# A change to a kernel

A Trainium2 kernel in raw Bass. Each change is traced through the code before it is run; then its result is given, and at the end why.

## The inputs

From the reference program:

~~~python
D_MODEL = 2048
BATCH = 1
SEQ = 256
DEPTH = 2
DEC_BATCH = 8
DEC_SEQ = 8
PAST_LEN = 2048
PAGE_SIZE = 128
N_META = 16
N_EVEN = (DEPTH + 1) // 2
N_ODD = DEPTH // 2
D_A = D_MODEL // 2
H_A = 8
BS_A = D_A // H_A
CONV_A = 4
C_RG = 8.0
D_B = D_MODEL // 2
H_B = 8
DK_B = D_B // H_B
DV_B = D_B // H_B
CHUNK_B = 64
LB_FLOOR = 1e-30
D_C = D_MODEL // 2
GROUP_C = 16
G_C = D_C // GROUP_C
P_C = 64
D_FF = ((8 * D_MODEL // 3 + 127) // 128) * 128
CONV_F = 3
EPS = 1e-6
EVEN_SPLITS = (D_A, D_A, D_B, D_B, D_B, D_B)
EVEN_SPLIT_IDX = tuple(int(v) for v in np.cumsum(EVEN_SPLITS)[:-1])
kernel_name = "hybrid_rglru_hgrn2_s5_convffn_step"
F32 = jnp.float32
~~~

The reference program's inputs, by name, type and shape:

~~~text
x_prompt: float32 [1, 256, 2048]
x_sample: float32 [8, 8, 2048]
state_a_conv: float32 [1, 8, 3, 1024]
state_a_h: float32 [1, 8, 1024]
state_b_S: float32 [1, 8, 8, 128, 128]
state_c_re: float32 [1, 8, 64, 64]
state_c_im: float32 [1, 8, 64, 64]
state_ffn_conv: float32 [2, 8, 2, 5504]
meta_tokens: float32 [16, 2048]
g_mix: float32 [2, 2048]
w_in_e: float32 [1, 2048, 6144]
conv_a_w: float32 [1, 4, 1024]
conv_a_b: float32 [1, 1024]
w_ra: float32 [1, 8, 128, 128]
b_ra: float32 [1, 8, 128]
w_ia: float32 [1, 8, 128, 128]
b_ia: float32 [1, 8, 128]
lam_a: float32 [1, 1024]
lb_logits: float32 [1, 1024]
gn_b: float32 [1, 1024]
w_out_e: float32 [1, 2048, 2048]
w_in_c: float32 [1, 2048, 1024]
lam_re: float32 [1, 64, 64]
lam_im: float32 [1, 64, 64]
log_dt: float32 [1, 64]
bmat_re: float32 [1, 64, 64, 16]
bmat_im: float32 [1, 64, 64, 16]
cmat_re: float32 [1, 64, 16, 64]
cmat_im: float32 [1, 64, 16, 64]
d_skip: float32 [1, 1024]
w_glu_v: float32 [1, 1024, 2048]
w_glu_g: float32 [1, 1024, 2048]
g_ffn: float32 [2, 2048]
w_up: float32 [2, 2048, 5504]
w_gate: float32 [2, 2048, 5504]
conv_f_w: float32 [2, 3, 5504]
conv_f_b: float32 [2, 5504]
w_down: float32 [2, 5504, 2048]
g_final: float32 [2048]
~~~

## The kernel

This version passes the check below. Parts that the changes do not touch are left out, as marked.

~~~python
import numpy as np
import concourse.bass as bass
from concourse import mybir
from contextlib import ExitStack
F32 = mybir.dt.float32
F32R = mybir.dt.float32r
U32 = mybir.dt.uint32
ALU = mybir.AluOpType
ACT = mybir.ActivationFunctionType
ds = bass.ds
P = 128
D = 2048
DC = D // P
META, SEQ = 16, 256
TP = META + SEQ
NS, LS = 8, 8
T = TP + NS * LS
DA = D // 2
HEADS = DA // P
FFC = 43
DFF = FFC * P
EPS = 1e-6
# ... lines 23 to 29 left out
CH = 16
STEP = 4
BLK = 1 + CH + NS
# ... lines 33 to 36 left out
LEVELS = (0, 1, 2, 4, 8, 16, 32, 64, 128, 256)
SUB = 32
# ... lines 39 to 48 left out
YS_RING, SPREAD_RING = 3, 3
# ... lines 50 to 63 left out
        self.eng, self.sem, self.base, self.k, self.i, self.per = eng, sem, 0, 0, None, 0
    def then(self, ins):
        ins.then_inc(self.sem, 1)
        self.k += 1
        if self.i is None:
            self.eng.wait_ge(self.sem, self.base + self.k)
        else:
            self.eng.wait_ge(self.sem, self.i * self.per + (self.base + self.k))
# ... lines 72 to 99 left out
def plan():
    out, t, g = {}, 0, 0
    rows = [("head", HEADS, 12, 6, 3), ("wout", 8, 4, 2, 2)]
# ... lines 103 to 122 left out
STORES_A = len(conv_row_parts(216, 24)) + 2
STORES_F = len(conv_row_parts(774, 86))
STORES_C = 4
def build(nc, a, o):
    PH, _ = plan()
    ctx = ExitStack()
    with ctx:
        def sb(name, shape, dt=F32):
            return ctx.enter_context(nc.sbuf_tensor(name, shape, dt))
        def sem(name):
            return ctx.enter_context(nc.semaphore(name))
        X = sb("X", [P, DC, T])
# ... lines 135 to 138 left out
        ident = sb("ident", [P, P])
        ones = sb("ones", [P, P])
        masks = sb("masks", [P, 4])
        rs = sb("rs", [P, T])
        ssq = sb("ssq", [P, T])
# ... lines 144 to 155 left out
        act, at_h = place("act", [P, 16, 2, T], 0, F32R)
        h, at_u = place("h", [P, DC, 2, T], at_h, F32R)
        def union(at, *items):
            out = []
            for name, shape in items:
                t, at = place(name, shape, at)
                out.append(t)
            return out
        xin, rows = union(at_u, ("xin", [P, 3, D]), ("rows", [P, 9, P]))
# ... lines 165 to 189 left out
        xs, CT4, SC, fin5 = union(at_h, ("xs", [P, 2, PAIRS, XW]), ("CT4", [P, 8, 2, P]), ("SC", [P, PCH, 2, PAIRS]),
                                  ("fin5", [P, 1 + NS, 2, PAIRS]))
        io5o, = union(4 * 16 * P * STEP, ("io5o", [2 * PAIRS, 9, P]))
        U5, K5 = union(at_u, ("U5", [P, 8, STEP * XW]), ("K5", [P, STEP, 8, 2 * C5]))
        sp5, = union(at_u, ("sp5", [P, SPREAD_RING, 2, QUARTER, 4, CH]))
        sq5, = union(at_u + 4 * 8 * STEP * XW, ("sq5", [P, 2, QUARTER, 3, CH]))
        bp, bq = union(at_u + 4 * 8 * STEP * XW, ("bp", [P, PAIRS, C5]), ("bq", [P, PAIRS, C5]))
        A64 = ncva.rearrange("p s r c -> p (s r c)")[:, 0:3 * PAIRS].rearrange("p (k q) -> p k q", k=3)
        at_f = at_u + 18080
        CT1, CT2, C0, B2, AP5, eye5 = union(
            at_f, ("CT1", [P, 8, 2, P]), ("CT2", [P, 8, 2, P]), ("C0", [P, 2, PAIRS, C5]), ("B2", [P, 2, PAIRS, C5]),
            ("AP5", [P, 3, len(POWERS), PAIRS]), ("eye5", [P, C5]))
        C4, = union(at_f + 4 * (16 * P * 2 + 2 * PAIRS * C5), ("C4", [P, 2, PAIRS, C5]))
        skip5, = union(at_u + 4 * (8 * STEP * XW + STEP * 8 * 2 * C5), ("skip5", [P, 8, C5]))
        tw5, = union(at_u + 11424, ("tw5", [P, 2, PAIRS]))
        r5, CN, io5, Bn = union(at_f, ("r5", [PAIRS, 16, P]), ("CN", [P, 2, 8, P5]), ("io5", [2 * PAIRS, NS, P]),
                                ("Bn", [P, 2, PAIRS, C5]))
# ... lines 207 to 213 stand in the diff
        BA = (bank[3], bank[4])
        BM = (bank[5], bank[6])
        BO = bank[7]
# ... lines 217 to 230 left out
        dchain, pchain = sem("dchain"), sem("pchain")
# ... lines 232 to 237 left out
        out_dma = sem("out_dma")
# ... lines 239 to 257 left out
        scan5, kconv, quarters, fourth, carried, ends5, spread5, fin_made, fs_t, fs_c, y_made, y5g = (
            sem(n) for n in ("scan5", "kconv", "quarters", "fourth", "carried", "ends5", "spread5", "fin_made", "fs_t", "fs_c", "y_made", "y5g"))
        gsig = sem("gsig")
# ... lines 261 to 267 stand in the diff
            [(a["g_mix"].rearrange("l (c p) -> (l c) p", p=P), 32), (a["g_ffn"].rearrange("l (c p) -> (l c) p", p=P), 32),
             (flat(a["g_final"]), 16)],
            *[[(a["conv_f_w"].rearrange("l k (c p) -> (l k c) p", p=P)[86 * q:86 * q + 86], 86)] for q in range(3)],
# ... lines 271 to 277 left out
        def x_columns(eng, g):
            xp, xsm = a["x_prompt"][0], a["x_sample"].rearrange("s t d -> (s t) d")
            cols = slice(g * (D // 4), (g + 1) * (D // 4))
            for t, r0, r1, src in ((0, 0, META, a["meta_tokens"]), (0, META, P, xp[0:P - META]), (1, 0, P, xp[P - META:2 * P - META]),
                                   (2, 0, META, xp[2 * P - META:SEQ]), (2, META, META + NS * LS, xsm)):
                eng.dma_start(xin[r0:r1, t, cols], src[:, cols]).then_inc(x_in[g], 16)
        def one(t, c):
            return t[:, ds(c, 1), :].rearrange("p a t -> p (a t)")
# ... lines 286 to 289 left out
        def dcol(name, i, k=0):
            return prm[:, ds(i + (COL[name] + k), 1)]
        def padded(t, start, pitch):
            return t[:, start:start + NS * pitch].rearrange("p (s w) -> p s w", w=pitch)
        def samples(t):
            return t[:, TP:T].rearrange("p (s w) -> p s w", w=LS)
# ... lines 296 to 300 left out
        def level_cols(h):
            return T if h <= 4 else TP if h == 8 else TP - CH
# ... lines 303 to 305 left out
        def halves_of(t, h, half):
            return t.rearrange("p (b two w) -> p b two w", two=2, w=h)[:, :, half, :]
        EM_AT = {1: 0, 2: 168, 4: 252, 8: 294, 16: 311, 32: 319, 64: 323}
# ... lines 309 to 315 stand in the diff
            return prompt[:, :, 1:4, :], prompt[:, :, 0, :], t[:, TP:T].rearrange("p (s b e) -> p e b s", b=LS // STEP, e=STEP)
        def blocked(t):
            steps = t.rearrange("p (e x) -> p e x", e=STEP)
            late = steps[:, :, 0:3 * BLK].rearrange("p e (i x) -> p e i x", x=BLK)
            return (late[:, :, :, 0:PCH], steps[:, :, 3 * BLK:3 * BLK + PCH],
# ... lines 321 to 325 left out
        def times_power(eng, st, src, k, r, first, second, planes, j0=0, j1=8):
            q = slice(4 * j0, 4 * j1)
            eng.tensor_tensor(first, src[:, r, q], power(k, 1)[:, q], ALU.mult)
            st.then(eng.tensor_tensor(second, src[:, 1 - r, q], power(k, planes[r])[:, q], ALU.mult))
        def into_blocks(eng, first, second, plane):
            for g in range(2):
                rowsl = slice(g * P5, (g + 1) * P5)
                to = plane.rearrange("p j (q g c) -> p j q g c", q=4, g=2)[rowsl, :, :, g, :]
# ... lines 334 to 345 left out
        def _(e):
            e.dma_start(ident[:], a["c_ident"]).then_inc(consts_in, 16)
# ... lines 348 to 356 left out
            for j in range(12):
                load(ph, 0, j, a["w_in_e"][0], 8 * (j % 2), 8, columns[j // 2])
                if j == RING - 1:
                    e.dma_start(masks[:], a["c_masks"]).then_inc(rows_in, 16)
                    for q, sets in enumerate(rowsets):
                        r = 0
                        for src, n in sets if q else ():
                            e.dma_start(rows[r:r + n, q, :], src).then_inc(rows_in, 16)
# ... lines 365 to 373 left out
            def ffn(l):
                for p, (f0, n) in enumerate(PARTS):
# ... lines 376 to 378 left out
                    with e.Fori(0, 8) as i:
                        for j in range(4):
                            k0, kn = halves(n)[j // 2]
                            load(PH[f"down{l}{p}"], i, j, a["w_down"][l], f0 + k0, kn, i * (2 * P) + j % 2 * P)
# ... lines 383 to 385 left out
                    load(PH["win"], i, j, a["w_in_c"][0], 8 * (j % 2), 8, i * (2 * P) + (j // 2) * P)
            with e.Fori(0, 8) as i:
# ... lines 388 to 400 stand in the diff
            def round_tile(ph, i, j):
                e.wait_ge(landed[j % RING], (ph.slot_use(i, j) + 1) * 16)
                e.wait_ge(used, ph.tile(i, j) + 1 + RING)
                sc.activation(wh[:, j % RING, :], raw[:, j % RING, :], ACT.Copy).then_inc(rounded, 1)
            def hi_of_x(ph, i, r, g, c):
                e.wait_ge(evac, ph.group(i, r) + 1 + BANK_CREDIT)
                sc.activation(part(h, c, 0), one(X, c), ACT.Copy, scale=prm[:, ds(c + g, 1)]).then_inc(h_hi, 1)
            def norm_root(n):
                e.wait_ge(ms_inv, n + 1)
                sc.activation(rs[:], rs[:], ACT.Sqrt).then_inc(rstd, 1)
            r = 0
            for src, n in rowsets[0]:
                e.dma_start(rows[r:r + n, 0, :], src).then_inc(gains_in, 16)
                r += n
            x_columns(e, 1)
            def row_columns(q):
# ... lines 417 to 419 left out
                sc.activation(prm[:, c0:c0 + w], RB[q % 4][:, 0:w], ACT.Copy).then_inc(rows_c, 1)
            def round_first(j):
                e.wait_ge(landed[j], 16)
                sc.activation(wh[:, j, :], raw[:, j, :], ACT.Copy).then_inc(rounded, 1)
            row_columns(0)
            e.wait_ge(rows_c, 1)
            for g in range(4):
                for c in range(4 * g, 4 * g + 4):
                    e.wait_ge(x_t, c + 1)
                    sc.activation(h[:, c, 0, :], XB[c % 6][:, 0:T], ACT.Copy, scale=col("g_mix", c)).then_inc(h_hi, 1)
# ... lines 430 to 432 left out
                for t, n in enumerate((P, P, T - 2 * P)):
                    ins = sc.activation(sqj[0:n, t, g, :], xin[0:n, t, g * (D // 4):(g + 1) * (D // 4)], ACT.Square,
                                        accum_out=tsq[0:n, t, g:g + 1])
# ... lines 436 to 447 left out
            def head(i, ended):
                n = i + 1
                for j in range(12):
# ... lines 451 to 455 left out
                    if j == 1:
                        e.wait_ge(evac, ph.group(i, 0) + 1 + BANK_CREDIT)
                        sc.activation(FM[:], FZ[:], ACT.Sigmoid).then_inc(sg, 1)
                        sc.activation(K[:, 0:T], FZ[:], ACT.Sigmoid, scale=-1.0).then_inc(sk, 1)
# ... lines 460 to 463 left out
                    if j == 8:
# ... lines 465 to 473 left out
                        sc.activation(TV[0:80, 2, :], BO[0:80, 256:384], ACT.Copy).then_inc(tv_copied, 1)
# ... lines 475 to 477 left out
                    if j == 10:
# ... lines 479 to 482 left out
                        sc.activation(AA[:], RT[:], ACT.Exp, scale=tiny[:, 0, ds(i, 1)]).then_inc(aa, 1)
                        sc.activation(CT[:, 0:T], RT[:], ACT.Tanh, scale=tiny[:, 0, ds(i, 1)]).then_inc(th, 1)
                    if j == 11:
                        e.wait_ge(t_in, n)
                        sc.activation(RT[:], RT[:], ACT.Sqrt, scale=-1.0).then_inc(mu, 1)
                        e.wait_ge(past_read, n)
                        sc.activation(OT[:], BO[:, 0:P], ACT.Copy).then_inc(past_copied_out, 1)
            def keys_taken(i):
                e.wait_ge(kt, i + 1)
                sc.activation(TK[:, 0:2, :], BM[0][:, 0:256].rearrange("p (a n) -> p a n", a=2), ACT.Copy)
                sc.activation(TK[0:80, 2, :], BM[0][0:80, 256:384], ACT.Copy).then_inc(tk_copied, 1)
# ... lines 494 to 496 left out
            def states_stored(i):
                e.wait_ge(s_done, i * NS + 2 * NS)
                e.wait_ge(sr_copied, i + 1)
                e.dma_start(o["p_b_S"][0, 0, ds(i, 1)].rearrange("a k v -> k (a v)"), SR[:]).then_inc(s_out, 16)
                e.dma_start(o["s_b_S"][0, :, ds(i, 1)].rearrange("s a k v -> k s (a v)"), SS[:]).then_inc(s_out, 16)
            def output_taken(i):
                e.wait_ge(inter, i + 2)
                sc.activation(OB[:], BO[:, 0:T], ACT.Copy)
                sc.activation(W[:], BO[:, 0:T], ACT.Square).then_inc(oo, 1)
            def end_of(i, j):
# ... lines 507 to 510 left out
                if j == 1:
                    e.wait_ge(u_ready, i * 3 + 3)
                    e.wait_ge(s_out, i * 32 + 16)
                    sc.activation(SR[:], BA[0][:, 0:P], ACT.Copy).then_inc(sr_copied, 1)
                if j == 2:
                    e.wait_ge(oa, n)
                    sc.activation(part(act, i * 2, 0), HH[:], ACT.Copy).then_inc(act_hi, 1)
                if j == 5:
                    e.wait_ge(oinv, n)
                    sc.activation(SB[:], SB[:], ACT.Sqrt).then_inc(osq, 1)
                if j == 6:
                    e.wait_ge(ob, n)
                    sc.activation(part(act, i * 2 + 1, 0), OB[:], ACT.Copy).then_inc(act_hi, 1)
# ... lines 524 to 548 left out
            def store_rows(src, parts, dst_p, dst_s):
                for q, r0, n, whose, to in parts:
                    dst = dst_p if whose == "p" else dst_s
                    e.dma_start(dst[to:to + n], src[r0:r0 + n, q, :]).then_inc(out_dma, 16)
            def past_copied(l, qs):
                for q in qs:
                    w = min(P, 688 - q * P)
                    e.wait_ge(sf_t, l * 6 + q + 1)
                    sc.activation(SF.rearrange("p a f -> p (a f)")[:, q * P:q * P + w], TB[q % 4][:, 0:w], ACT.Copy).then_inc(sf_c, 1)
            def last_copied(l, qs):
                for q in qs:
                    w = min(P, 774 - q * P)
                    e.wait_ge(nc_t, 3 + l * 7 + q + 1)
                    sc.activation(orow[0:w, q, :], TB[q % 4][0:w, 0:P], ACT.Copy).then_inc(nc_c, 1)
            with e.Fori(2, 4) as i:
                wout(i)
            for q in range(3):
                w = (P, 216 - P, 72)[q]
                e.wait_ge(nc_t, q + 1)
                sc.activation(orow[0:w, q, :], TB[q][0:w, 0:P], ACT.Copy).then_inc(nc_c, 1)
# ... lines 569 to 571 left out
            e.dma_start(o["p_a_h"][0].rearrange("s (c p) -> (s c) p", p=P), orow[0:8, 2, :]).then_inc(out_dma, 16)
            e.dma_start(o["s_a_h"][0].rearrange("s (c p) -> (s c) p", p=P), orow[8:72, 2, :]).then_inc(out_dma, 16)
            wout(4)
            past_copied(0, range(0, 4))
            wout(5)
# ... lines 577 to 583 stand in the diff
                    e.wait_ge(y_t, i * 2 + (r + 1))
# ... lines 585 to 592 stand in the diff
                    cc = l * FFC + f0
                    def up(i, first=False):
                        for j in range(4):
# ... lines 596 to 598 left out
                            if j == 1:
                                e.wait_ge(up_in, i + (cc + 1))
                                sc.activation(CV[:, 0:UPW - 2], UP[:, 2:UPW], ACT.Identity,
                                              scale=dcol("conv_f_w", i, (l * 3 + 2) * FFC + f0),
# ... lines 603 to 606 left out
                            if j == 3:
                                e.wait_ge(prod, i + (cc + 1))
                                sc.activation(part(act, i, 0), AC[:], ACT.Copy).then_inc(act_hi, 1)
                    if p == 0:
                        up(0, True)
                    with e.Fori(int(p == 0), n) as i:
# ... lines 613 to 625 stand in the diff
                        for i in range(5):
                            down(i)
                        with e.Fori(5, ph.bodies) as i:
                            down(i)
                        continue
                    if last:
                        down(0)
                        with e.Fori(1, 4) as i:
                            down(i)
                        e.wait_ge(out_dma, 16 * (STORES_A if l == 0 else STORES_A + STORES_F + STORES_C))
                        last_copied(l, range(0, 4))
                        down(4)
                        last_copied(l, range(4, 7))
# ... lines 639 to 645 stand in the diff
            def poles(b, j):
                if (b, j) == (0, 1):
                    e.wait_ge(a5v, 1)
# ... lines 649 to 652 left out
                if (b, j) == (0, 3):
                    e.wait_ge(a5v, 3)
                    sc.activation(r5[:, 10, :], r5[:, 9, :], ACT.Sin)
                    sc.activation(r5[:, 11, :], r5[:, 9, :], ACT.Sin, scale=0.5).then_inc(a5a, 1)
                if (b, j) == (4, 0):
                    e.wait_ge(t5, 2)
                    for r in range(2):
                        for hb in range(2):
                            for g in range(2):
                                rowsl = slice(g * P5, (g + 1) * P5)
                                src = bank[3 + 2 * r + hb][rowsl].rearrange("p (q g c) -> p q g c", g=2, c=C5)[:, :, g, :]
                                sc.activation(C0[rowsl, r, 16 * hb:16 * hb + 16, :], src, ACT.Copy)
                    e.wait_ge(t5, 3)
                    sc.activation(st5.rearrange("p s r k -> p (s r k)"), bank[2], ACT.Copy).then_inc(c0_made, 1)
# ... lines 667 to 671 left out
            for i in range(4):
                for j in range(4):
# ... lines 674 to 683 left out
                    if (i, j) in BX_COPIED:
                        k = BX_COPIED.index((i, j))
                        for b in range(4):
                            r, hb = b // 2, b % 2
                            e.wait_ge(bt_t, 4 * k + b + 1)
                            sc.activation(BT[:, 4 * hb:4 * hb + 4, k, r, :], bank[3 + b].rearrange("p (j n) -> p j n", j=4),
                                          ACT.Copy).then_inc(bt_c, 1)
            for j in range(8):
                e.wait_ge(x5, j + 1)
                take_x(lambda to, x: sc.activation(to, x, ACT.Copy), j).then_inc(x5a, 1)
            e.wait_ge(ct4_zero, 1)
            for g in range(2):
                rowsl = slice(g * P5, (g + 1) * P5)
# ... lines 697 to 703 left out
            sc.activation(SCt[:, :, :, 0:PCH:4], SC[:, 0:PCH:4].rearrange("p c r q -> p r q c"), ACT.Copy).then_inc(fourth, 1)
            sc.activation(fin5[:, 0], SC[:, PCH - 1], ACT.Copy).then_inc(fin_made, 1)
# ... lines 706 to 708 left out
            def ends(u):
                q = slice(u * QUARTER, (u + 1) * QUARTER)
                sc.activation(sp5[:, u % SPREAD_RING, :, :, 3, :], SCt[:, :, q, 0:CH], ACT.Copy).then_inc(ends5, 1)
            for u in range(SPREAD_RING):
                ends(u)
            for k in range(8):
# ... lines 715 to 717 left out
                ys = ys5[:, k % YS_RING]
# ... lines 719 to 723 left out
                sc.activation(act[:, k, 0, :], ys, ACT.Copy).then_inc(act_hi, 1)
# ... lines 725 to 727 left out
            def glu(i):
                for j in range(4):
# ... lines 730 to 733 left out
                    if j % 2:
                        hi_of_x(ph, i, j, COL["g_ffn"] + DC, i * 2 + j // 2)
            with e.Fori(0, 4) as i:
                glu(i)
            for b, (s0, n) in enumerate(((0, 4), (4, 4), (8, 1))):
                e.wait_ge(fs_t, b + 1)
                sc.activation(io5o[:, s0:s0 + n, :].rearrange("p s n -> p (s n)"), TB[b][0:2 * PAIRS, 0:n * P], ACT.Copy).then_inc(fs_c, 1)
            e.wait_ge(fs_c, 3)
            for r, (np_, ns_) in enumerate((("p_c_re", "s_c_re"), ("p_c_im", "s_c_im"))):
                e.dma_start(o[np_][0, 0].rearrange("(q g) p -> q (g p)", g=2), io5o[32 * r:32 * r + 32, 0, :]).then_inc(out_dma, 16)
                e.dma_start(o[ns_][0].rearrange("s (q g) p -> q s (g p)", g=2), io5o[32 * r:32 * r + 32, 1:9, :]).then_inc(out_dma, 16)
# ... lines 745 to 748 left out
            with e.Fori(6, 8) as i:
                glu(i)
            e.wait_ge(out_dma, 16 * (STORES_A + STORES_F + STORES_C))
# ... lines 752 to 758 stand in the diff
                sc.activation(yg[:, r, 0:TP], X[:, DC - 2 + r, 0:TP], ACT.Copy, scale=col("g_final", DC - 2 + r)).then_inc(yg_done, 1)
                if r == 0:
                    sc.activation(rs[:, 0:1], ones[:, 0:1], ACT.Sqrt)
            for r in range(2):
                e.wait_ge(y_t, DC + 1 + r)
                sc.activation(yo[:, 0:2, (DC - 2 + r) * P:(DC - 1 + r) * P], bank[2 + r][:, 0:2 * P].rearrange("p (t n) -> p t n", t=2), ACT.Copy) \
                    .then_inc(y_c, 1)
            e.wait_ge(mean_inv, 1)
            sc.activation(rs3[:, 0:2], rs3[:, 0:2], ACT.Sqrt).then_inc(root, 1)
# ... lines 768 to 782 stand in the diff
            gp = nc.gpsimd
            st = Steps(e, pchain)
            def square(xc):
                st.then(gp.tensor_tensor(sq[:], xc, xc, ALU.mult))
                gp.tensor_tensor(ssq[:], ssq[:], sq[:], ALU.add).then_inc(ssq_added, 1)
            e.wait_ge(once, 1)
            e.wait_ge(rows_t, 9)
            with e.Fori(0, HEADS) as i:
                n = i + 1
                e.dma_start(WR[:, 0, :], a["w_ra"][0, ds(i, 1)].rearrange("a k n -> k (a n)")).then_inc(wr_in, 16)
                e.dma_start(WR[:, 1, :], a["w_ia"][0, ds(i, 1)].rearrange("a k n -> k (a n)")).then_inc(wr_in, 16)
# ... lines 794 to 801 left out
                for s in range(1, NLV - 1):
                    h, cols = LEVELS[s], level_cols(LEVELS[s])
# ... lines 804 to 811 left out
                    if s == 6:
# ... lines 813 to 816 left out
                        e.dma_start(SS[:], a["state_b_S"][0, :, ds(i, 1)].rearrange("s a k v -> k s (a v)")).then_inc(ss_in, 16)
                e.wait_ge(lv_done, i * NLV + NLV)
                e.wait_ge(lv_ready, i * LVR + LVR)
                gp.tensor_tensor(K[:, 0:TP - CH], K[:, 0:TP - CH], decays(CH)[:, PCH - 1:PCH].to_broadcast([P, TP - CH]), ALU.mult)                     .then_inc(ks_end, 1)
# ... lines 821 to 829 left out
            def squares(ph, groups, norm):
# ... lines 831 to 833 left out
                with e.Fori(0, bodies) as i:
                    st.enter(i, 2)
                    for r in range(2):
                        e.wait_ge(evac, ph.group(i, groups[r]) + 1 + BANK_CREDIT)
                        e.wait_ge(ssq_added, i * 2 + ((norm - 1) * DC + r))
                        square(one(X, i * 2 + r))
                    st.leave(bodies)
                if norm == 4:
                    e.wait_ge(evac, ph.group(bodies, groups[0]) + 1 + BANK_CREDIT)
                    e.wait_ge(ssq_added, norm * DC - 2)
                    st.then(gp.tensor_tensor(sq[:, 0:TP], X[:, DC - 2, 0:TP], X[:, DC - 2, 0:TP], ALU.mult))
                    gp.tensor_tensor(ssq[:, 0:TP], ssq[:, 0:TP], sq[:, 0:TP], ALU.add).then_inc(ssq_added, 1)
# ... lines 846 to 888 left out
            e.wait_ge(out_dma, 16 * (STORES_A + STORES_F))
# ... lines 890 to 893 left out
            for g in range(2):
                rowsl = slice(g * P5, (g + 1) * P5)
# ... lines 896 to 899 left out
            for k in range(1, STEP):
# ... lines 901 to 906 left out
                for g in range(2):
                    rowsl = slice(g * P5, (g + 1) * P5)
# ... lines 909 to 934 left out
        def _(e):
# ... lines 936 to 948 left out
            def norm_inverse(n):
                e.wait_ge(ms_done, n + 1)
                st.then(v.tensor_scalar(rs[:], BO[:, 0:T], 1.0 / D, EPS, ALU.mult, ALU.add))
                v.reciprocal(rs[:], rs[:]).then_inc(ms_inv, 1)
# ... lines 953 to 960 left out
            v.memset(tiny[:, 11, 7:8], 0.0).then_inc(y_c, 2)
# ... lines 962 to 977 left out
            for r0, u0 in ((0, 0), (32, 2), (64, 4)):
                own = ident[r0:r0 + 32, CH + u0 * LS:CH + (u0 + 4) * LS].rearrange("p (m w) -> p m w", w=LS)
# ... lines 980 to 1034 left out
            def head(i, ended):
                n = i + 1
                def level(s):
# ... lines 1038 to 1047 left out
                    elif h < P:
                        nb = P // (2 * h)
                        pairs = AT01.rearrange("p c (b two w) -> p c b two w", two=2, w=h)[:, :, :, 1, :]
                        own = EM[:, EM_AT[h]:EM_AT[h] + 2 * nb].bitcast(U32).rearrange("p (c b) -> p c b", c=2).unsqueeze(3)
                        ins = v.copy_predicated(pairs, own.to_broadcast([P, 2, nb, h]), src[:, 0:P].rearrange("p (c b w) -> p c b w", c=2, w=h))
                        if h <= 8:
                            cols = level_cols(h) - 2 * P
# ... lines 1055 to 1250 left out
            def ffn(l, gnext, norm_next):
                for p, (f0, n) in enumerate(PARTS):
# ... lines 1253 to 1256 left out
                    def up(i, first=False):
                        for j in range(4):
# ... lines 1259 to 1266 left out
                            if j == 1:
# ... lines 1268 to 1270 left out
                                v.tensor_tensor(UPs[:, :, 2:2 + LS], samples(pv), samples(rs), ALU.mult).then_inc(evac, 1)
# ... lines 1272 to 1281 left out
                            if j == 3:
# ... lines 1283 to 1287 left out
                                v.tensor_tensor(samples(AC), samples(GT), CVs[:, :, 0:LS], ALU.mult).then_inc(prod, 1)
# ... lines 1289 to 1304 left out
                    def down(i):
                        for j in range(4):
                            if j >= 2:
                                add_to_x(ph, i, j - 2, j)
                            split_tile(ph, i, j)
                            if j >= 2:
                                low_of_sum(i, j - 2, g, norm_next)
                            if l == 0 and p == 1 and isinstance(i, int):
                                poles(i, j)
# ... lines 1314 to 1325 left out
            for i in range(ph.bodies):
                for j in range(4):
# ... lines 1328 to 1334 left out
                    if i == 0 and j == 1:
                        norm_inverse(NORMS["win"])
                        e.wait_ge(out_dma, 16 * (STORES_A + STORES_F))
# ... lines 1338 to 1424 left out
            with e.Fori(0, ph.bodies) as i:
                st.enter(i, 2)
                for j in range(4):
                    if j % 2:
# ... lines 1429 to 1431 left out
                        v.tensor_tensor(one(X, c), one(X, c), VT[:], ALU.add).then_inc(evac, 2)
                    split_tile(ph, i, j)
                    if j % 2:
                        lo_of_x(c, COL["g_ffn"] + DC, i * 2 + (3 * DC + j // 2 + 1))
                st.leave(ph.bodies)
# ... lines 1437 to 1445 stand in the diff
            e.wait_ge(root, 1)
# ... lines 1447 to 1462 stand in the diff
        def _(e):
            pe = nc.tensor
            def tile(ph, i, j, kn, x, b, first, last, halfway=None, t0=0, before_last=None, t1=T):
                e.wait_ge(split, ph.tile(i, j) + 1 + CREDIT)
                slot, out = j % RING, bank[b][:, t0:t1]
                for k in range(kn):
                    if before_last is not None and k == kn - 1:
                        before_last()
                    hi, lo = (half[:, t0:t1] for half in x(k))
# ... lines 1472 to 1484 left out
            def mean_squares(n):
                e.wait_ge(ssq_added, n * DC)
                pe.matmul(BO[:, 0:T], ones[:], ssq[:], start=True, stop=True).then_inc(ms_done, 1)
# ... lines 1488 to 1493 left out
            def rows_turned(q):
                w = (80, 86, 86, 86, 86, 88, 64, 96, 96)[q]
                pe.transpose(RB[q % 4][:, 0:w], rows[0:w, q, :], ident[0:w, 0:w]).then_inc(rows_t, 1)
# ... lines 1497 to 1509 left out
            def level(i, s):
# ... lines 1511 to 1519 left out
                if h < SUB:
                    for b in key_blocks(h):
                        t0, p0 = b * SUB, b * SUB % P
# ... lines 1523 to 1528 left out
                elif h < P:
                    for b in range(level_cols(h) // (2 * h)):
                        t0, p0 = b * 2 * h, b * 2 * h % P
# ... lines 1532 to 1538 left out
            def head(i, ended):
                n = i + 1
                for j in range(12):
                    if j % 2 == 0:
                        free(ph, i, j // 2)
                    if not ended and j == 0:
                        e.wait_ge(h_lo, DC - 4)
                    if not ended and j == 1:
                        token_mean_squares()
                        e.wait_ge(h_lo, DC)
# ... lines 1549 to 1595 left out
            def end_of(i, j):
# ... lines 1597 to 1620 left out
                if j == 5:
# ... lines 1622 to 1624 left out
                    pe.matmul(BO[:, 0:T], ones[:], W[:], start=True, stop=True).then_inc(oms, 1)
# ... lines 1626 to 1636 left out
            def early(ph, t, then):
# ... lines 1638 to 1667 left out
            def past_turned(l, qs):
                for q in qs:
# ... lines 1670 to 1672 left out
                    pe.transpose(TB[q % 4][:, 0:w], srow[0:w, q, :], ident[0:w, 0:w]).then_inc(sf_t, 1)
            def last_turned(l, qs):
                flat = NCF.rearrange("p s r f -> p (s r f)")
                for q in qs:
# ... lines 1677 to 1679 left out
                    pe.transpose(TB[q % 4][0:w, 0:P], flat[:, q * P:q * P + w], ident[:]).then_inc(nc_t, 1)
# ... lines 1681 to 1683 left out
            for q, src in enumerate((flatn[:, 0:P], flatn[:, P:216], hlast.rearrange("p s c -> p (s c)"))):
                pe.transpose(TB[q][0:src.shape[1], 0:P], src, ident[:]).then_inc(nc_t, 1)
# ... lines 1686 to 1693 left out
            def poles(b, j):
# ... lines 1695 to 1699 left out
                if (b, j) == (3, 3):
# ... lines 1701 to 1707 left out
                    for s in range(NS):
                        ins = pe.transpose(bank[2][:, s * 64:(s + 1) * 64], io5[:, s, :], ident[0:64, 0:64])
                    ins.then_inc(t5, 1)
            def tables(k):
# ... lines 1712 to 1714 left out
                for b in range(4):
                    for m in range(4):
                        ins = pe.transpose(bank[3 + b][:, m * P:(m + 1) * P], BX[:, b // 2, 4 * (b % 2) + m, :], ident[:])
                    ins.then_inc(bt_t, 1)
                for j in range(8):
                    for r in range(2):
                        for q in range(4):
# ... lines 1722 to 1733 stand in the diff
                    k0, kn = halves(n)[j // 2]
                    if j < 2:
# ... lines 1736 to 1742 stand in the diff
                    k0, kn = halves(n)[half]
                    for k in ks:
                        whi, wlo = (w[:, 2 * half:2 * half + 2, k * P:(k + 1) * P] for w in (wh, wl))
                        hi, lo = (act[:, k0 + k, r, OUT_T[2]:T] for r in range(2))
                        pe.matmul(out, hi, whi, start=half == 0 and k == 0, stop=False)
                        pe.matmul(out, lo, whi, start=False, stop=False)
# ... lines 1749 to 1768 stand in the diff
                    ph = PH[f"up{l}{p}"]
                    def up(i, first=False):
                        for j in range(4):
                            if l == 1 and first and j == 0:
                                e.wait_ge(evac, ph.group(0, 0) + BANK_CREDIT - 2)
                            elif j % 2 == 0:
                                free(ph, i, j // 2)
                            if first and j < 2:
                                e.wait_ge(h_lo, split_h - (DC // 2 if j == 0 else 1))
# ... lines 1778 to 1781 left out
                    if p == 0:
                        up(0, True)
                    with e.Fori(int(p == 0), n) as i:
# ... lines 1785 to 1791 stand in the diff
                                free(ph, i, j)
                            if j in (0, 2):
                                e.wait_ge(act_lo, made + k0 + kn)
                            tile(ph, i, j, kn, from_act(k0), ph.bank(j % 2), j < 2, j >= 2, None, l * META)
# ... lines 1796 to 1802 stand in the diff
                            down(i)
                        with e.Fori(unrolled, ph.bodies) as i:
                            down(i)
                    else:
                        down(0)
                        with e.Fori(1, 4) as i:
                            down(i)
                        e.wait_ge(nc_v, l + 1)
                        e.wait_ge(sf_c, 6 * (l + 1))
                        last_turned(l, range(0, 4))
# ... lines 1813 to 1819 stand in the diff
            ph = PH["win"]
            def win(i, first=False):
                for j in range(4):
                    if j % 2 == 0:
                        free(ph, i, j // 2)
                    if first and j < 2:
                        e.wait_ge(h_lo, 3 * DC - (DC // 2 if j == 0 else 1))
                    tile(ph, i, j, 8, from_h(8 * (j % 2)), ph.bank(j // 2), j % 2 == 0, j % 2 == 1,
                         before_last=(lambda: e.wait_ge(h_lo, 3 * DC)) if first and j == 1 else None)
# ... lines 1829 to 1914 left out
def kernel(**inputs):
# ... lines 1916 to 1918 left out
    rows = np.arange(P)
# ... lines 1920 to 1929 left out
~~~

## The check

Each version is built for the chip and then run in the instruction-level simulator with its race detector on. The run must end, and the outputs must be finite and agree with the reference within bounds. A version can fail by a data race, a semaphore race, a deadlock, NaN or inf, wrong values, a read of memory that it has not written, or a refusal by the build. The simulator fills memory that was never written with NaN and refuses most reads of bytes that still belong to an earlier tile.

## Change 1, to the kernel above

~~~diff
--- before.py
+++ after.py
@@ -207,7 +207,7 @@
         CX, = union(at_f, ("CX", [P, 2, 8, P]))
         CTs5 = (CT1, CT2, CT3, CT4)
         GS, VT = union(at_u, ("GS", [P, T]), ("VT", [P, T]))
-        yo, GF, XL, S2, s2 = union(at_h, ("yo", [P, 3, D]), ("GF", [P, 2 * P]), ("XL", [P, 2 * P]), ("S2", [P, 2 * P]), ("s2", [P, 1]))
+        yo, GF, S2, s2 = union(at_h, ("yo", [P, 3, D]), ("GF", [P, 2 * P]), ("S2", [P, 2 * P]), ("s2", [P, 1]))
         yg, sql, rs3 = union(at_u, ("yg", [P, 2, T]), ("sql", [P, T]), ("rs3", [P, 3]))
         wide = [ctx.enter_context(nc.psum_tensor(f"banks{4 * i}", [P, 4, 512], F32)) for i in range(2)]
         bank = [wide[i // 4][:, i % 4, :] for i in range(8)]
@@ -261,7 +261,7 @@
         yg_done, y_t, y_c = sem("yg_done"), sem("y_t"), sem("y_c")
         sql_made, sums, mean_inv, root, by_dve, by_act = (
             sem(n) for n in ("sql_made", "sums", "mean_inv", "root", "by_dve", "by_act"))
-        late_done, y_late, gf_in = sem("late_done"), sem("y_late"), sem("gf_in")
+        late_done, late_sq, late_sums, s2_zero, gf_in = sem("late_done"), sem("late_sq"), sem("late_sums"), sem("s2_zero"), sem("gf_in")
         block = ctx.enter_context(nc.Block())
         flat = lambda x: x.rearrange("(c p) -> c p", p=P)
         rowsets = [
@@ -309,7 +309,8 @@
         XAs, CTs = padded(XA, 3 + TP, 3 + LS), padded(CT, 3 + TP, 3 + LS)
         UPs, CVs = padded(UP, 2 + TP, 2 + LS), padded(CV, 2 + TP, 2 + LS)
         OUT_T = (META, META + P, T - P)
-        PIECES = [(t, slice(64 if t == 2 else 0, P), slice(c, c + D // 2)) for t in (0, 1, 2) for c in (0, D // 2)]
+        HALF, LATE, ACT_COLS = D // 2, slice(64, P), 320
+        PIECES = [(t, slice(c, c + HALF)) for t in (0, 1) for c in (0, HALF)] + [(2, slice(ACT_COLS, HALF)), (2, slice(0, ACT_COLS))]
         NORMS = {"head": 0, "up00": 1, "win": 2, "up10": 3, "final": 4}
         def by_block(t):
             prompt = t[:, 0:TP].rearrange("p (c i e) -> p e i c", i=CH // STEP, e=STEP)
@@ -388,13 +389,16 @@
                 for j in range(4):
                     load(PH["glu"], i, j, a["w_glu_v" if j % 2 == 0 else "w_glu_g"][0], 0, 8, i * (2 * P) + (j // 2) * P)
             ffn(1)
-            yp, ys = o["y_prompt"][0], o["y_sample"].rearrange("s t d -> (s t) d")
+            yp, ys = o["y_prompt"][0], o["y_sample"].rearrange("s t (g c) -> g (s t) c", g=2)
             e.wait_ge(used, PH["up12"].tile(PH["up12"].bodies - 1, 3) + 1 + CREDIT)
             e.dma_start(GF[64:P, :], a["g_final"][D - 2 * P:D].partition_broadcast(64)).then_inc(gf_in, 16)
-            for done, n, k in ((by_dve, 1, 0), (by_act, 1, 2), (by_dve, 2, 1), (by_dve, 3, 3), (by_dve, 4, 4), (by_act, 2, 5)):
-                t, rowsl, cols = PIECES[k]
+            for done, n, k in ((by_dve, 1, 0), (by_act, 1, 2), (by_dve, 2, 1), (by_dve, 3, 3)):
+                t, cols = PIECES[k]
                 e.wait_ge(done, n)
-                e.dma_start(ys[:, cols] if t == 2 else yp[t * P:(t + 1) * P, cols], yo[rowsl, t, cols]).then_inc(out_dma, 16)
+                e.dma_start(yp[t * P:(t + 1) * P, cols], yo[:, t, cols]).then_inc(out_dma, 16)
+            e.wait_ge(by_dve, 4)
+            e.wait_ge(by_act, 2)
+            e.dma_start(ys, yo[:, 2, 0:HALF]).then_inc(out_dma, 16)
         @block.scalar
         def _(e):
             sc = nc.scalar
@@ -577,7 +581,7 @@
             past_copied(0, range(4, 6))
             with e.Fori(6, 8) as i:
                 wout(i)
-            def to_tokens(ph, i, j):
+            def to_tokens(ph, i, j, late):
                 r = j % 2
                 if j >= 2:
                     e.wait_ge(evac, ph.group(i, r) + 1 + BANK_CREDIT)
@@ -585,8 +589,9 @@
                     sc.activation(yg[:, r, :], one(X, i * 2 + r), ACT.Copy, scale=prm[:, ds(i * 2 + (COL["g_final"] + r), 1)]).then_inc(yg_done, 1)
                 elif not (isinstance(i, int) and i == 0):
                     e.wait_ge(y_t, i * 2 + (r + 1))
-                    sc.activation(yo[:, :, ds(i * (2 * P) + (r - 2) * P, P)], bank[2 + r][:, 0:3 * P].rearrange("p (t n) -> p t n", t=3), ACT.Copy) \
-                        .then_inc(y_c, 1)
+                    sc.activation(yo[:, 0:2, ds(i * (2 * P) + (r - 2) * P, P)], bank[2 + r][:, 0:2 * P].rearrange("p (t n) -> p t n", t=2), ACT.Copy)
+                    own = slice(64 * late, 64 * late + 64)
+                    sc.activation(yo[own, 2, ds(i * (2 * P) + ((r - 2) * P - HALF * late), P)], bank[2 + r][own, 2 * P:3 * P], ACT.Copy).then_inc(y_c, 1)
             def ffn(l, gnext):
                 for p, (f0, n) in enumerate(PARTS):
                     ph = PH[f"up{l}{p}"]
@@ -613,13 +618,13 @@
                         up(i)
                     ph = PH[f"down{l}{p}"]
                     last = p == len(PARTS) - 1
-                    def down(i):
+                    def down(i, late=False):
                         for j in range(4):
                             round_tile(ph, i, j)
                             if last and gnext is not None and j >= 2:
                                 hi_of_x(ph, i, j - 2, gnext, i * 2 + j - 2)
                             if last and gnext is None:
-                                to_tokens(ph, i, j)
+                                to_tokens(ph, i, j, late)
                             if l == 0 and p == 1 and isinstance(i, int):
                                 poles(i, j)
                     if l == 0 and p == 1:
@@ -639,7 +644,7 @@
                         e.wait_ge(nc_c, 3 + l * 7 + 7)
                         store_last(l)
                         with e.Fori(5, ph.bodies - (l == 1)) as i:
-                            down(i)
+                            down(i, True)
                     else:
                         with e.Fori(0, ph.bodies) as i:
                             down(i)
@@ -752,7 +757,7 @@
             ffn(1, None)
             ph = PH["down12"]
             for j in range(2):
-                to_tokens(ph, 7, j)
+                to_tokens(ph, 7, j, True)
             for r in range(2):
                 e.wait_ge(evac, ph.group(7, r) + 1 + BANK_CREDIT)
                 e.wait_ge(y_t, DC - 1 + r)
@@ -768,15 +773,17 @@
             e.wait_ge(root, 1)
             e.wait_ge(y_c, DC + 2)
             def scaled(k):
-                t, rowsl, cols = PIECES[k]
-                sc.activation(yo[rowsl, t, cols], yo[rowsl, t, cols], ACT.Copy, scale=rs3[rowsl, t:t + 1]).then_inc(by_act, 1)
+                t, cols = PIECES[k]
+                sc.activation(yo[:, t, cols], yo[:, t, cols], ACT.Copy, scale=rs3[:, t:t + 1]).then_inc(by_act, 1)
             scaled(2)
+            e.wait_ge(s2_zero, 1)
+            e.wait_ge(late_done, 1)
+            sc.activation(S2[LATE, :], bank[7][LATE, 0:2 * P], ACT.Square, accum_out=s2[LATE, 0:1]).then_inc(late_sq, 1)
             e.wait_ge(mean_inv, 2)
-            sc.activation(rs3[64:P, 2:3], rs3[64:P, 2:3], ACT.Sqrt).then_inc(root, 1)
+            sc.activation(rs3[:, 2:3], rs3[:, 2:3], ACT.Sqrt).then_inc(root, 1)
             e.wait_ge(root, 2)
-            e.wait_ge(y_late, 1)
             scaled(5)
-            e.wait_ge(out_dma, 16 * (STORES_A + 2 * STORES_F + STORES_C + 6))
+            e.wait_ge(out_dma, 16 * (STORES_A + 2 * STORES_F + STORES_C + 5))
             e.wait_ge(s_out, 32 * HEADS + 16)
         @block.gpsimd
         def _(e):
@@ -1437,9 +1444,10 @@
             ffn(1, None, 4)
             e.wait_ge(evac, PH["down12"].group(7, 1) + 1 + BANK_CREDIT)
             v.tensor_tensor(sql[:, META:TP], X[:, DC - 1, META:TP], X[:, DC - 1, META:TP], ALU.mult).then_inc(sql_made, 1)
+            v.memset(s2[:], 0.0).then_inc(s2_zero, 1)
             def scaled(k):
-                t, rowsl, cols = PIECES[k]
-                v.tensor_scalar(yo[rowsl, t, cols], yo[rowsl, t, cols], rs3[rowsl, t:t + 1], None, ALU.mult).then_inc(by_dve, 1)
+                t, cols = PIECES[k]
+                v.tensor_scalar(yo[:, t, cols], yo[:, t, cols], rs3[:, t:t + 1], None, ALU.mult).then_inc(by_dve, 1)
             e.wait_ge(sums, 1)
             st.then(v.tensor_scalar(rs3[:, 0:2], wide[1][:, 0:2, 0:1].rearrange("p t a -> p (t a)"), 1.0 / D, EPS, ALU.mult, ALU.add))
             v.reciprocal(rs3[:, 0:2], rs3[:, 0:2]).then_inc(mean_inv, 1)
@@ -1447,16 +1455,13 @@
             e.wait_ge(y_c, DC + 2)
             for k in (0, 1, 3):
                 scaled(k)
-            late, early = slice(64, P), rs3[64:P, 2:3]
-            st.then(v.tensor_scalar(early, bank[6][late, 0:1], 1.0 / D, EPS, ALU.mult, ALU.add))
-            e.wait_ge(late_done, 1)
-            st.then(v.tensor_copy(XL[late, :], bank[7][late, 0:2 * P]))
-            st.then(v.tensor_tensor(S2[late, :], XL[late, :], XL[late, :], ALU.mult))
-            st.then(v.tensor_reduce(s2[late, :], S2[late, :], mybir.AxisListType.X, ALU.add))
-            st.then(v.scalar_tensor_tensor(out=early, in0=s2[late, :], scalar=1.0 / D, in1=early, op0=ALU.mult, op1=ALU.add))
-            v.reciprocal(early, early).then_inc(mean_inv, 1)
+            st.then(v.tensor_scalar(rs3[:, 2:3], bank[6][:, 0:1], 1.0 / D, EPS, ALU.mult, ALU.add))
             e.wait_ge(gf_in, 16)
-            v.tensor_tensor(yo[late, 2, D - 2 * P:D], XL[late, :], GF[late, :], ALU.mult).then_inc(y_late, 1)
+            e.wait_ge(late_sq, 1)
+            st.then(v.tensor_tensor(yo[LATE, 2, HALF - 2 * P:HALF], bank[7][LATE, 0:2 * P], GF[LATE, :], ALU.mult))
+            e.wait_ge(late_sums, 1)
+            st.then(v.scalar_tensor_tensor(out=rs3[:, 2:3], in0=bank[5][:, 1:2], scalar=1.0 / D, in1=rs3[:, 2:3], op0=ALU.mult, op1=ALU.add))
+            v.reciprocal(rs3[:, 2:3], rs3[:, 2:3]).then_inc(mean_inv, 1)
             e.wait_ge(root, 2)
             scaled(4)
         @block.tensor
@@ -1722,12 +1727,20 @@
                             ins = pe.matmul(bank[2][32 * q:32 * q + 32, (8 * k + j) * C5:(8 * k + j + 1) * C5],
                                             BX[:, r, j, 32 * q:32 * q + 32], C0[:, r, 4 * j + q, :], start=r == 0, stop=r == 1)
                 ins.then_inc(bx_used, 1)
-            def to_tokens(i, r, windows=3):
+            def to_tokens(i, r, samples=None):
                 e.wait_ge(yg_done, i * 2 + (r - 1))
                 e.wait_ge(y_c, i * 2 + (r - 1))
-                for t, t0 in enumerate(OUT_T[0:windows]):
+                for t, t0 in enumerate(OUT_T[0:2]):
                     ins = pe.transpose(bank[2 + r][:, t * P:(t + 1) * P], yg[:, r, t0:t0 + P], ident[:])
+                if samples == "late":
+                    ins = pe.transpose(bank[2 + r][:, 2 * P:3 * P], yg[:, r, OUT_T[2]:T], ident[:])
+                elif samples == "early":
+                    ins = pe.transpose(bank[2 + r][0:T - TP, 2 * P:3 * P], yg[:, r, TP:T], ident[:])
                 ins.then_inc(y_t, 1)
+            def both_halves(out, rows, column):
+                for g in range(2):
+                    ins = pe.matmul(out[64 * g:64 * g + 64], rows, column, start=True, stop=True)
+                return ins
             def last_down(ph, n):
                 i = ph.bodies - 1
                 for j in range(4):
@@ -1736,7 +1749,7 @@
                         free(ph, i, j)
                     tile(ph, i, j, kn, from_act(k0), ph.bank(j % 2), j < 2, j >= 2, None, META, t1=TP)
                     if j < 2:
-                        to_tokens(i, j)
+                        to_tokens(i, j, "late")
                 e.wait_ge(nc_c, 3 + 2 * 7)
                 out = bank[7][:, 0:2 * P].rearrange("p (c n) -> p c n", c=2)
                 def samples_of(half, ks):
@@ -1749,20 +1762,23 @@
                         ins = pe.matmul(out, hi, wlo, start=False, stop=half == 1 and k == kn - 1)
                     return ins
                 samples_of(0, range(0, 2))
-                to_tokens(DC // 2, 0, 2)
+                to_tokens(DC // 2, 0)
                 samples_of(0, range(2, 4))
                 e.wait_ge(ssq_added, 4 * DC - 1)
-                for t in range(3):
-                    pe.matmul(bank[4 + t][:, 0:1], ssq[:, OUT_T[t]:OUT_T[t] + P], ones[:, 0:1], start=True, stop=t == 2)
+                for t in range(2):
+                    pe.matmul(bank[4 + t][:, 0:1], ssq[:, OUT_T[t]:OUT_T[t] + P], ones[:, 0:1], start=True, stop=False)
+                both_halves(bank[6][:, 0:1], ssq[:, TP:T], ones[:, 0:1])
                 e.wait_ge(sql_made, 1)
                 for t in range(2):
                     ins = pe.matmul(bank[4 + t][:, 0:1], sql[:, OUT_T[t]:OUT_T[t] + P], ones[:, 0:1], start=False, stop=True)
                 ins.then_inc(sums, 1)
-                to_tokens(DC // 2, 1, 2)
+                to_tokens(DC // 2, 1)
                 for r in range(2):
                     pe.matmul(bank[7][:, r * P:(r + 1) * P], X[:, DC - 2 + r, OUT_T[2]:T], ident[:], start=False, stop=False, skip_group_check=True)
                 samples_of(0, range(4, 7))
                 samples_of(1, range(0, 7)).then_inc(late_done, 1)
+                e.wait_ge(late_sq, 1)
+                both_halves(bank[5][:, 1:2], ident[:, LATE], s2[:, 0:1]).then_inc(late_sums, 1)
             def ffn(l):
                 split_h = DC * (2 if l == 0 else 4)
                 for p, (f0, n) in enumerate(PARTS):
@@ -1785,7 +1801,7 @@
                         up(i)
                     made = 16 + l * 8 + l * FFC + f0
                     ph = PH[f"down{l}{p}"]
-                    def down(i):
+                    def down(i, samples="early"):
                         for j in range(4):
                             k0, kn = halves(n)[j // 2]
                             if j < 2:
@@ -1796,7 +1812,7 @@
                             if l == 0 and p == 1 and isinstance(i, int):
                                 poles(i, j)
                             if l == 1 and p == len(PARTS) - 1 and j < 2 and not (isinstance(i, int) and i == 0):
-                                to_tokens(i, j)
+                                to_tokens(i, j, samples)
                     if p < len(PARTS) - 1:
                         unrolled = 5 if l == 0 and p == 1 else 0
                         for i in range(unrolled):
@@ -1813,7 +1829,7 @@
                         down(4)
                         last_turned(l, range(4, 7))
                         with e.Fori(5, ph.bodies - l) as i:
-                            down(i)
+                            down(i, "late")
                         if l == 1:
                             last_down(ph, n)
             ffn(0)
~~~

### Trace

1. Hunks in order.
- Union at `at_h`: `XL` goes, so `S2` and `s2` move down 1024 bytes.
- Semaphores: `y_late` goes; `late_sq`, `late_sums`, `s2_zero` come.
- `PIECES` becomes (t, cols) with six entries; `HALF`=1024, `LATE`=64:128, `ACT_COLS`=320.
- Sync queue: `ys` becomes a [2, 64, 1024] view; five stores instead of six.
- Scalar `to_tokens`: two copies, window 2 packed by halves; `down` gets `late`; the two calls at i=7 pass True.
- Scalar tail: a Square from bank 7 with `accum_out`, Sqrt on all of `rs3[:, 2:3]`.
- Vector tail: memset of `s2`, new order of the final arithmetic.
- PE: `to_tokens` with `samples`, `both_halves`, bank 6 and bank 5 column 1, a last wait on `late_sq`.

2. Geometry. T = 16+256+64 = 336, TP = 272, `OUT_T` = (16, 144, 208). A late transpose of `yg[:, r, 208:336]` puts samples (272..335) on output partitions 64..127. An early one, `yg[:, r, TP:T]`, is 64 columns to `bank[2 + r][0:T - TP, 2 * P:3 * P]`, partitions 0..63. Both shapes are consistent, and start partition 0 is a legal column tile.

3. Do PE and ScalarE agree on which trip is late? Trip i carries chunk 2(i-1)+r. At i=1, r=0 the PE waits `yg_done` ≥ 1 and ScalarE writes columns 256-256 = 0, early, partitions 0..63. At i=4, r=1 the chunk is 7, columns 896..1023. Both sides run `down(0)`, `Fori(1, 4)` and `down(4)` with the defaults. From i=5 both pass late: 5·256-256-1024 = 0. At i=7, r=1: 1792-128-1024 = 640, ending at 768. PE's `last_down` passes "late" and ScalarE's `to_tokens(ph, 7, j, True)` matches. Each ScalarE copy reads only the partitions that the trip's transpose wrote, so the stale half of bank 2+r is never read.

4. `y_c` accounting. The first ScalarE copy has no increment; the second has. ScalarE is a strict FIFO by the Trainium skill's TensorE page, on queue depths, and the pair `TK[:, 0:2, :]` then `TK[0:80...]` uses the same form; an increment on the second follows the first. Total: 2 from the memset, 14 from trips 1..7, 2 for chunks 14 and 15, giving 18 = `DC + 2`. The waits agree.

5. Coverage of `yo[:, 2, 0:1024]`. Partitions 0..63: chunks 0..7 fill 0..1023. Partitions 64..127: chunks 8..13 fill 0..767, and VectorE's `yo[LATE, 2, HALF - 2 * P:HALF]` fills 768..1023 from bank 7 times `GF`. That is `g_final[D-256:D]`, the right gain for chunks 14 and 15. Every byte is written before the store.

6. Does bank 6 hold the sums on both halves? `both_halves(bank[6][:, 0:1], ssq[:, TP:T], ones[:, 0:1])` writes [64,1] at partitions 0 and 64. The `start` of the second clears bits only in quadrants 2 and 3, so the first stays; each is a group of one anyway. VectorE reads bank 6 after `sums`, which a later matmul increments, and the TensorE page states that matmuls complete in program order. Closed.

7. Bank 5 is reused: `both_halves(bank[5][:, 1:2], ident[:, LATE], s2[:, 0:1])`. Could it meet VectorE's read of `wide[1][:, 0:2, 0:1]`? That read precedes `mean_inv` 1; ScalarE waits for that before the Sqrt giving `root` 1, and issues the Square after it; PE waits `late_sq`. Ordered, so no collision. The cleared bits concern column 0, which is finished and already read. Its product: out[m] = sum over k of ident[k, 64+m]·s2[k] = s2[64+m], on both halves.

8. Would rows 0..63 of `s2` be NaN times 0? `v.memset(s2[:], 0.0).then_inc(s2_zero, 1)` fills all 128; ScalarE waits `s2_zero` before `accum_out=s2[LATE, 0:1]`, and PE follows through `late_sq`. Whether the accumulator overwrites or adds, zero is the right seed. `s2` lies at `at_h` + 26624, inside old `h`; its last reader, `up12` on PE, precedes the `down12` groups whose sums VectorE has already taken when it reaches the memset. `S2` is written by ScalarE after `late_done`, later still.

9. Bank 7: ScalarE's Square reads after `late_done`. VectorE's tensor_tensor waits `late_sq`, so the two readers never overlap, which the PSUM page would otherwise call a collision. PE writes bank 7 no more. VectorE has one PSUM input in each new instruction (`bank[7]` with `GF`; `bank[5]` with `rs3`), which is legal, and there is no pair of SBUF inputs in different quadrants.

10. Arithmetic: `rs3[:, 2:3]` = ssq/D + EPS, then plus s2/D, reciprocal, Sqrt. `ssq` for samples lacks chunks 14 and 15: GpSimd adds chunk 14 only over `0:TP`, and `sql` starts at META and ends at TP. Bank 7 supplies both, with X added by the identity matmuls. Complete, with no double count.

11. Deadlock? PE's last wait needs ScalarE's Square, which needs `late_done` (earlier on PE), `s2_zero`, `root` 1 and `scaled(2)`. VectorE waits `gf_in`, `late_sq`, `late_sums`, then gives `mean_inv` 2; ScalarE gives `root` 2; VectorE runs `scaled(4)`. No cycle. The removed `y_late` wait guarded a read of all the late columns; `scaled(5)` now reads only 0:320, all written by ScalarE under `y_c`. `scaled(4)` reads 320:1024, including VectorE's own write, closed by `st.then`.

12. Stores. `by_dve` goes 1..4 for k = 0, 1, 3, 4 and `by_act` 1, 2 for k = 2, 5. The four prompt stores wait for matching counts, and the sample store waits for 4 and 2. Total 4+1 = 5 agrees with `STORES_C + 5`. Destination element (g, row, c) is row·2048+g·1024+c, and source partition 64g+row matches in flat order.

13. Is the store legal? The source is [128, 1024], the destination [2, 64, 1024]. The SBUF side steps partitions in dim 0 only, and the destination names each element once. The shapes differ while the element counts are equal, 131072. The DMA page reports DRAM copies whose two sides split their dims differently; for an SBUF source the Trainium skill does not say whether the builder demands equal shapes. k = 2 engines only costs time.

14. Weighing: no ordering or value fault appears. The riskiest new access is PE's write of bank 5 column 1, closed by `e.wait_ge(late_sq, 1)`. The residual doubt is a build refusal of the unequal store shapes. The version is expected to pass.

Verdict before the run: it passes the check (chance of passing: 83 in 100).

### Result

The version passed the check. It also gave the right result on a Trainium2 chip.

## Why change 1 passed

A near version failed with a data race:

~~~text
PsumBankConflict: PSUM bank conflict (core 0): Activation READ(banks4) and the earlier DVE READ(banks4) both use PSUM bank 7, partitions 64-95, and nothing orders them: the earlier instruction is DVE instruction #2654 and engine Activation is only synchronized with DVE instructions through #2649.
Prior Instruction I-5888 : DVE TensorTensor wait:S[late_done]>=1 out=[dt.float32@yo_136_set+398080:[[6144, 64], [1, 256]]] in=[dt.float32@banks4_set+132608:[[2048, 64], [1, 256]], dt.float32@GF_137_set+16384:[[256, 64], [1, 256]]] op=AluOpType.mult  update:S[dchain]++1
[cut]
~~~

From that version to this one:

~~~diff
--- before.py
+++ after.py
@@ -1458,8 +1458,8 @@
             st.then(v.tensor_scalar(rs3[:, 2:3], bank[6][:, 0:1], 1.0 / D, EPS, ALU.mult, ALU.add))
             e.wait_ge(gf_in, 16)
-            e.wait_ge(late_done, 1)
+            e.wait_ge(late_sq, 1)
             st.then(v.tensor_tensor(yo[LATE, 2, HALF - 2 * P:HALF], bank[7][LATE, 0:2 * P], GF[LATE, :], ALU.mult))
             e.wait_ge(late_sums, 1)
-            st.then(v.scalar_tensor_tensor(out=rs3[:, 2:3], in0=bank[6][:, 1:2], scalar=1.0 / D, in1=rs3[:, 2:3], op0=ALU.mult, op1=ALU.add))
+            st.then(v.scalar_tensor_tensor(out=rs3[:, 2:3], in0=bank[5][:, 1:2], scalar=1.0 / D, in1=rs3[:, 2:3], op0=ALU.mult, op1=ALU.add))
             v.reciprocal(rs3[:, 2:3], rs3[:, 2:3]).then_inc(mean_inv, 1)
             e.wait_ge(root, 2)
@@ -1779,5 +1779,5 @@
                 samples_of(1, range(0, 7)).then_inc(late_done, 1)
                 e.wait_ge(late_sq, 1)
-                both_halves(bank[6][:, 1:2], ident[:, LATE], s2[:, 0:1]).then_inc(late_sums, 1)
+                both_halves(bank[5][:, 1:2], ident[:, LATE], s2[:, 0:1]).then_inc(late_sums, 1)
             def ffn(l):
                 split_h = DC * (2 if l == 0 else 4)
~~~

The easiest place to break is the tail, where ScalarE and VectorE both read the late sums in `bank[7][LATE, 0:2 * P]`. VectorE's `e.wait_ge(late_sq, 1)` holds its multiply until ScalarE's `ACT.Square` has finished, so two engines never read one bank and quadrant together. The rule is on the PSUM skill page, which includes reads against reads, and the message enforces it.

The near version waited `late_done` there. PE's increment released both engines at once. The message names the DVE TensorTensor I-5888 with `wait:S[late_done]>=1`, and an Activation READ of bank 7, partitions 64-95, that nothing orders. The Activation instruction is not printed; it is likely the Square, the printed ScalarE read of bank 7 in that tail.

The other differing lines move the second sum from `bank[6][:, 1:2]` to `bank[5][:, 1:2]`. In the near version PE's write of bank 6 waited only for `late_sq`, which does not depend on VectorE's read of `bank[6][:, 0:1]`; that was a second unordered pair (the printed part of the message does not report it). Bank 5 is safe because VectorE's read of it comes before `mean_inv` 1, then `root` 1, the Square, and `late_sq`.

The trace in hindsight. The forecast was right. Step 9 decided it: VectorE's multiply waits `late_sq`, so the two readers of bank 7 are apart, exactly the pair in the near version's message. Step 7 closes the second risk, bank 5, through `mean_inv` 1, `root` 1 and `late_sq`. Recounting gives `y_c` 2 + 14 + 2 = 18, `s2` at 24576 + 1024 + 1024 = 26624, and last late columns 640 to 768. Step 4 rested partly on a reading of strict FIFO as completion order; a simulator pass does not settle that for the chip. The result settles step 13's doubt: the builder took the [128, 1024] source with the [2, 64, 1024] destination.

To carry over. When a change lets a second engine read a PSUM bank that another engine is also released to read, check that one of the two waits for the other's completion, not just for the producer. When a late PE write shares a bank with a value another engine reads, check that its wait chain includes that read.
